# A change to a kernel

A Trainium2 kernel in raw Bass. Each change is traced through the code before it is run; then its result is given, and at the end why.

## The inputs

From the reference program:

~~~python
D_MODEL = 1024
BATCH = 1
SEQ = 512
DEPTH = 2
N_A_LAYERS = DEPTH // 2
N_B_LAYERS = DEPTH - N_A_LAYERS
D_FF = 4 * D_MODEL
NORM_EPS = 1e-6
NEG = -1e30
DIFF_HEAD_DIM = 64
DIFF_HEADS = D_MODEL // (2 * DIFF_HEAD_DIM)
Q_BLOCK = 128
REL_BUCKETS = 32
REL_MAX_DIST = 128
REL_HEADS = 2 * DIFF_HEADS
NSA_HEAD_DIM = 64
NSA_HEADS = D_MODEL // NSA_HEAD_DIM
NSA_KV_HEADS = 4
NSA_GROUP = NSA_HEADS // NSA_KV_HEADS
CMP_LEN = 32
CMP_STRIDE = 16
CMP_HIDDEN = 256
SLC_LEN = 64
SLC_TOPK = 16
SLC_FORCED_LOCAL = 2
FORCE_BONUS = 1e4
WINDOW = 512
NSA_Q_BLOCK = 32
NSA_IN_COLS = NSA_HEADS * NSA_HEAD_DIM + 3 * NSA_HEADS
KV_COLS = 6 * NSA_KV_HEADS * NSA_HEAD_DIM
N_A = DEPTH // 2
N_B = DEPTH - N_A
PLE_DIM = 256
EPS = 1e-6
ROPE_THETA = 10000.0
A_HEADS = 4
A_DQK = 128
A_DV = 256
A_QK = A_HEADS * A_DQK
A_VW = A_HEADS * A_DV
A_CONV = 4
A_CHUNK = 64
A_COLS = 2 * A_QK + 3 * A_VW + 2 * A_HEADS
B_KV_HEADS = 4
B_HD = 128
DILATED_GROUPS = ((128, 1), (512, 4), (2048, 16))
def setup_inputs(seed=0):
    out = dict(first_inputs(seed))
    for name, value in second_inputs(seed + 1).items():
        if name != "x":
            out[name + "_2"] = value
    return out
def setup_inputs(seed=0):
    import zlib
    import numpy as np
    out = dict(_drawn_inputs(seed))
    spreads = {}
    factors = {'attn_norm': 5.327,
     'mlp_norm': 2.79,
     'a_subln': 6.844,
     'kv_ada_b': 6.995,
     'kv_norm': 8.0,
     'cmp_pos': 4.37,
     'final_norm': 2.691,
     'norm_kv_2': 4.522,
     'knorm_2': 8.0,
     'norm_b_2': 4.578,
     'qnorm_b_2': 8.0,
     'ple_norm_2': 5.075}
    for name, (base, spread) in spreads.items():
        noise = np.random.default_rng([zlib.crc32(name.encode()), seed]).standard_normal(out[name].shape)
        drawn = base * np.exp(spread * noise) if base else spread * noise
        out[name] = __import__('jax').numpy.asarray(drawn.astype(out[name].dtype))
    for name, factor in factors.items():
        out[name] = (out[name] * factor).astype(out[name].dtype)
    return out
~~~

## The kernel

This version passes the check below. Parts that the changes do not touch are left out, as marked.

~~~python
import math
from contextlib import ExitStack
import numpy as np
import concourse.bass as bass
from concourse import mybir
F32 = mybir.dt.float32
F32R = mybir.dt.float32r
ALU = mybir.AluOpType
ACT = mybir.ActivationFunctionType
AX = mybir.AxisListType
P = 128
T = 512
D = 1024
KC = D // P
# ... lines 15 to 23 left out
SCALE = HD ** -0.5
# ... lines 25 to 32 left out
HALF0 = {}
_n = 0
for _name, _c in STREAM:
    HALF0[_name] = _n
# ... lines 37 to 43 left out
COL0 = {}
_n = 0
for _name, _c in COLS:
    COL0[_name] = _n
# ... lines 48 to 137 left out
def place(nc, ctx):
# ... lines 139 to 141 left out
    ctx.enter_context(nc.sbuf_tensor("arena", [P, size // 4], F32))
    K = 1024
    reg = {}
    at = 0
# ... lines 146 to 272 left out
def program(nc, d, out):
    ctx = ExitStack()
    with ctx:
        sb = place(nc, ctx)
        x, hH, hL, raw, wH, wL, tmp, rstd = (sb[n] for n in ("x", "hH", "hL", "raw", "wH", "wL", "tmp", "rstd"))
        cols, mods, ident, one = sb["cols"], sb["mods"], sb["ident"], sb["one"]
        bank = ctx.enter_context(nc.psum_tensor("bank", [P, 8, T], F32))
        fscr = nc.dram_tensor("bias_rows", (HEADS, 640), F32, kind="Internal").ap()
        sems = {}
        def sem(name):
            if name not in sems:
                sems[name] = ctx.enter_context(nc.semaphore(name))
            return sems[name]
        raw_in = [sem(f"raw_in{i}") for i in range(2)]
        w_hi, w_lo = sem("w_hi"), sem("w_lo")
        half_used = sem("half_used")
        acc_free = [sem(f"acc_free{i}") for i in range(2)]
        ada_in = [sem(f"ada_in{i}") for i in range(2)]
        ada_used = sem("ada_used")
        par_in, x_in = sem("par_in"), sem("x_in")
        sq_done, stat_mm, ln_done, rstd_done = sem("sq_done"), sem("stat_mm"), sem("ln_done"), sem("rstd_done")
        tmp_done, hf_done, h_hi, h_lo = sem("tmp_done"), sem("hf_done"), sem("h_hi"), sem("h_lo")
        ready = sem("ready")
        silu_e, cb_ready = sem("silu_e"), sem("cb_ready")
        mod_ready = sem("mod_ready")
# ... lines 298 to 301 left out
        def col(name, c=0):
            return cols[:, COL0[name] + c:COL0[name] + c + 1]
        def mod(c):
            return mods[:, c:c + 1]
        def hi(act, n):
            act.wait_ge(raw_in[n % 2], 16 * (n // 2 + 1))
            if n >= 2:
                act.wait_ge(half_used, n - 1)
            act.activation(wH[:, n % 2, :], raw[:, n % 2, :], ACT.Copy).then_inc(w_hi, 1)
        def lo(dve, n):
            dve.wait_ge(w_hi, n + 1)
            dve.tensor_tensor(wL[:, n % 2, :], raw[:, n % 2, :], wH[:, n % 2, :].bitcast(F32),
                              ALU.subtract).then_inc(w_lo, 1)
        def acc_wait(pe, a):
            if a >= 2:
                pe.wait_ge(acc_free[a % 2], 4 * (a // 2))
        def evac(eng, a, m):
            return bank[:, 4 * (a % 2) + m, :], acc_free[a % 2]
        def three(pe, o, l, r, start, stop):
            pe.matmul(o, l[0], r[0], start=start, stop=False)
            pe.matmul(o, l[0], r[1], start=False, stop=False)
            return pe.matmul(o, l[1], r[0], start=False, stop=stop)
# ... lines 324 to 378 stand in the diff
            for c in range(KC):
                if c + 2 < KC:
                    if c >= 1:
# ... lines 382 to 398 stand in the diff
        def xw_evac(a0):
            def w(eng, c):
# ... lines 401 to 409 stand in the diff
                dve.scalar_tensor_tensor(out=x[:, c0 + m, :], in0=o, scalar=gate(c0 + m), in1=x[:, c0 + m, :],
                                         op0=ALU.mult, op1=ALU.add).then_inc(freed, 1)
        def ada_sum(dve, slot, dst):
            return dve.tensor_tensor_reduce(slot, slot, sb["cb"][:, :], 1.0, 0.0, ALU.mult, ALU.add, dst)
        def ada_dve(dve, k, dst=None):
            j = k - ADA_FIRST
            dve.wait_ge(ada_in[j % 2], 16 * (j // 2 + 1))
            ada_sum(dve, sb["adab"][:, j % 2, :], mod(k) if dst is None else dst).then_inc(ada_used, 1)
# ... lines 418 to 428 left out
        block = ctx.enter_context(nc.Block())
        A_TILE = {"a_in": 0, "a_out": 6, "mlp0": 8, "kv": 24, "b_in": 27, "b_out": 29, "mlp1": 31, "m_in": 47,
# ... lines 431 to 544 left out
        def diff_act(act):
# ... lines 546 to 575 left out
            def tail(i, r):
                act.wait_ge(y_t, 2 * i + r + 1)
                act.activation(hH[:, 4 * r:4 * r + 4, i * P:(i + 1) * P],
                               bank[:, 7, :].rearrange("p (h q) -> p h q", h=4), ACT.Copy,
                               scale=one[:, 3:4]).then_inc(y_hi, 1)
# ... lines 581 to 594 left out
        hid_hi, hid_sq, hid_lo = sem("hid_hi"), sem("hid_sq"), sem("hid_lo")
        aH, aL, relu = sb["aH"], sb["aL"], sb["relu"]
        mst = sem("mst")
        def mlp_pe(pe, layer, hbase):
            n0, a0, b0 = HALF0[f"mlp{layer}"], A_TILE[f"mlp{layer}"], 4 * KC * layer
# ... lines 600 to 609 stand in the diff
                                pe.wait_ge(h_lo, hbase - KC + k + 1)
# ... lines 611 to 631 stand in the diff
                        act.wait_ge(hid_lo, g * 8 + (b0 + 4))
                    for m in range(4):
                        act.activation(relu[:, m, :], bank[:, 4 * st + m, :], ACT.Relu).then_inc(acc_free[st], 1)
# ... lines 635 to 672 stand in the diff
                for nn in range(8):
                    n = n0 + nn + 2
                    sp.wait_ge(w_lo, g * 8 + (n - 1))
                    sp.dma_start(raw[:, n % 2, :], d["wts"][bass.ds(g * 8 + n, 1)].rearrange("o p n -> (o p) n"))\
                        .then_inc(raw_in[n % 2], 16)
                    if layer == 0:
                        for r in range(2):
                            c = 2 * nn + r
                            sp.wait_ge(ada_used, g * 16 + (32 + c - 1))
# ... lines 682 to 687 stand in the diff
            dve.wait_ge(mod_ready, step + 1)
        def mod_scale(dve, c0, gain):
            g = COL0[gain[0]] + gain[1]
            dve.scalar_tensor_tensor(out=mods[:, c0:c0 + KC], in0=mods[:, c0:c0 + KC], scalar=1.0,
                                     in1=cols[:, g:g + KC], op0=ALU.add, op1=ALU.mult).then_inc(mod_ready, 1)
# ... lines 693 to 729 left out
        def act_first(act):
            for name, dst in (("cols", cols[:, :]), ("ident", ident[:, :]), ("oh", sb["oh"][:, :]),
# ... lines 732 to 734 left out
                else:
# ... lines 736 to 742 stand in the diff
                act.activation(sb["frow"][:, r * T:r * T + w], bank[0:HEADS, 6 + r, 0:w], ACT.Copy,
                               scale=1.0 / SCALE).then_inc(f_row, 1)
            act.wait_ge(lam_s, 2)
            act.activation(cc[:, 0, 2:4], cc[:, 0, 0:2], ACT.Exp).then_inc(lam_e, 1)
# ... lines 747 to 753 stand in the diff
                hi(act, 2 * a + 2)
                hi(act, 2 * a + 3)
                act.wait_ge(half_used, 2 * a + 2)
# ... lines 757 to 761 left out
                if a == 3:
                    for h in range(HEADS):
                        act.wait_ge(bt_mm, h + 1)
                        act.activation(sb["bt"][:, h, :], bank[:, h % 4, :], ACT.Copy).then_inc(bt_out, 1)
# ... lines 766 to 778 stand in the diff
                dve.memset(dst, value).then_inc(ready, 1)
            dve.memset(sb["mstage"][:, :], 0.0).then_inc(mst, 1)
            dve.wait_ge(silu_e, 1)
            ce, cb = sb["ce"][:, :], sb["cb"][:, :]
            dve.tensor_scalar(ce, ce, 1.0, None, ALU.add).then_inc(cb_ready, 1)
            dve.wait_ge(cb_ready, 1)
            dve.reciprocal(ce, ce).then_inc(cb_ready, 1)
# ... lines 786 to 791 stand in the diff
                    for r in range(2):
                        l = sb["lamb"]
                        dve.tensor_tensor_reduce(l[:, 2 * r, :], l[:, 2 * r, :], l[:, 2 * r + 1, :], 1.0, 0.0,
                                                 ALU.mult, ALU.add, cc[:, 0, r:r + 1]).then_inc(lam_s, 1)
# ... lines 796 to 802 left out
                for k in range(4):
                    ada_sum(dve, sb[f"ada{g // 2}"][:, 4 * (g % 2) + k, :], mod(4 * g + k)).then_inc(ada_pre, 1)
            lo(dve, 1)
# ... lines 806 to 812 stand in the diff
                ada_dve(dve, 17 + 2 * n)
            diff_dve(dve)
            dve.wait_ge(ada_used, 24)
# ... lines 816 to 832 stand in the diff
            pe.wait_ge(par_in, 96)
            pe.matmul(bank[0:HEADS, 6, :], sb["rb"][:, :], sb["oh"][:, 0:T], start=True, stop=True).then_inc(f_mm, 1)
            pe.matmul(bank[0:HEADS, 7, 0:P], sb["rb"][:, :], sb["oh"][:, T:640], start=True, stop=True).then_inc(f_mm, 1)
            for a in range(6):
# ... lines 837 to 845 left out
                tile_mm(pe, a, 2 * a, tok=a >= 4, hbase=0 if a == 0 else None)
# ... lines 847 to 854 stand in the diff
# ... lines 855 to 857 left out
        kv2, kd, vB, gx, gt, gate = (sb[n] for n in ("kv2", "kd", "vB", "gx", "gt", "gate"))
# ... lines 859 to 938 left out
        SCORED = [sum(len(x[3]) for x in UNITS[:u + 1]) for u in range(UN)]
# ... lines 940 to 1174 left out
        def sp_second(sp):
            for n in range(N_KV + 2, HALF0["mlp1"] + 2):
# ... lines 1177 to 1179 left out
                        sp.dma_start(sb[name].ap(), d[name]).then_inc(par3_in, 16)
# ... lines 1181 to 1189 stand in the diff
                hi(act, n + 3)
                act.wait_ge(half_used, n + 2)
                if a < 26:
                    spread(act, a, kv2 if a == 24 else kd, 1 if a == 24 else 0)
                else:
# ... lines 1195 to 1201 stand in the diff
            hi(act, N_C1)
            hi(act, N_C1 + 1)
# ... lines 1204 to 1220 left out
            act.activation(sB[0:48, 0, :], bank[0:48, 6, :], ACT.Copy).then_inc(g_e, 1)
            act.wait_ge(g_mm, 2)
            act.activation(gate[:, :, :, :].rearrange("p t h b -> p t (h b)"),
# ... lines 1224 to 1243 stand in the diff
            dve.wait_ge(par2_in, 64)
            for j in range(2):
                dve.wait_ge(ada_in[j], 16 * (ADA_ALL - ADA_FIRST) // 2)
            dve.wait_ge(acc_free[0], 4 * 13)
# ... lines 1248 to 1254 stand in the diff
            flat_dve(dve, 1)
            gelu_dve(dve, 0)
            lo(dve, N_C1)
# ... lines 1258 to 1279 left out
            dve.tensor_scalar(gate[:, :, :, :], gate[:, :, :, :], 1.0, None, ALU.add).then_inc(g_ready, 1)
            dve.wait_ge(g_ready, 1)
# ... lines 1282 to 1299 stand in the diff
            for a in (24, 25, 26):
                tile_mm(pe, a, N_KV + 2 * (a - 24), tok=a == 26, hbase=16 if a == 24 else None)
# ... lines 1302 to 1318 left out
            pe.wait_ge(acc_free[0], 4 * 15)
# ... lines 1320 to 1327 stand in the diff
        gm_hi, gm_lo, gg_mm = sem("gm_hi"), sem("gm_lo"), sem("gg_mm")
# ... lines 1329 to 1549 left out
        p_in, p_hi, p_lo, ple_x = (sem(n) for n in (
# ... lines 1551 to 1567 left out
        def ple_dve(dve, l, a, n):
# ... lines 1569 to 1579 left out
            for t in range(2):
# ... lines 1581 to 1584 left out
                for m in range(4):
# ... lines 1586 to 1591 stand in the diff
            pe.wait_ge(p_lo, l + 1)
            pe.wait_ge(w_lo, n + 5)
# ... lines 1594 to 1601 left out
        def sp_third(sp):
            for n in range(N_MI + 2, HALF0["kv2"] + 2):
                if n == N_MO + 2:
                    sp.wait_ge(y_lo, 16 + 8)
                    sp.dma_start(pF[:, :, :], d["p"][0]).then_inc(p_in, 16)
# ... lines 1607 to 1617 stand in the diff
                hi(act, n + 2)
                hi(act, n + 3)
                act.wait_ge(half_used, n + 2)
# ... lines 1621 to 1623 left out
                for m in range(4):
# ... lines 1625 to 1635 left out
                    else:
# ... lines 1637 to 1640 left out
                        act.activation(tmp[:, q % 3, :], o, ACT.Sigmoid).then_inc(zz_e, 1)
                if a == 54:
# ... lines 1643 to 1660 stand in the diff
            for a in range(47, 55):
                n = N_MI + 2 * (a - 47)
                lo(dve, n + 2)
# ... lines 1664 to 1674 left out
                for m in range(4):
# ... lines 1676 to 1678 left out
                    dve.tensor_tensor(zM[:, m, w], o, tmp[:, q % 3, :], ALU.mult).then_inc(freed, 1)
# ... lines 1680 to 1692 stand in the diff
            tile_mm(pe, 47, N_MI, hbase=40)
            for a in range(48, 55):
# ... lines 1695 to 1697 left out
                tile_mm(pe, a, N_MI + 2 * (a - 47), tok=a >= 49)
            pe.wait_ge(acc_free[0], 4 * 28)
            m_rows_pe(pe)
# ... lines 1701 to 1708 stand in the diff
            "rp", "hn_cp", "hn_sq", "hn_mm", "hn_ex", "hn_y"))
# ... lines 1710 to 1944 left out
        def act_fourth(act):
            def split2(a, n):
# ... lines 1947 to 1954 stand in the diff
            head_stat(act, 0)
# ... lines 1956 to 1962 stand in the diff
# ... lines 1963 to 1976 left out
# ... lines 1977 to 1984 stand in the diff
            for tab, g in (("rpK", "knorm"), ("rpQ", "qnorm")):
# ... lines 1986 to 1999 stand in the diff
                if t >= 2:
                    head_dve(dve, t - 1)
            lo(dve, N_DI + 8)
# ... lines 2003 to 2009 left out
# ... lines 2010 to 2019 stand in the diff
            tile_mm(pe, 61, N_K2, hbase=56)
            tile_mm(pe, 62, N_K2 + 2, tok=True)
# ... lines 2022 to 2031 left out
            for a in (67, 68):
# ... lines 2033 to 2045 stand in the diff
# ... lines 2046 to 2048 left out
            sp_fourth(sp)
# ... lines 2050 to 2061 stand in the diff
            dve_fourth(dve)
        @block.tensor
# ... lines 2064 to 2079 left out
~~~

## The check

Each version is built for the chip and then run in the instruction-level simulator with its race detector on. The run must end, and the outputs must be finite and agree with the reference within bounds. A version can fail by a data race, a semaphore race, a deadlock, NaN or inf, wrong values, a read of memory that it has not written, or a refusal by the build. The simulator fills memory that was never written with NaN and refuses most reads of bytes that still belong to an earlier tile. The race detector takes semaphore waits and drains, with what follows from them, as order. Queue order serves between TensorE's matmuls and transposes, except in the row-tile case below; on another engine it does not order a compute instruction's write after an earlier compute instruction's read, whatever the distance. It also counts as data races, when nothing orders them, two engines on one PSUM bank and 32-partition quadrant, reads included; two matmuls from different row tiles of one tiling mode into one bank and quadrant; and two Pool instructions in which different Q7 cores both read or both write the same 16 partitions, the cores being counted from each operand's start partition. A wait on an engine's compute instruction covers its earlier compute instructions. Most reads of SBUF or PSUM bytes last written under another tensor's name are refused, padding included.

## Change 1, to the kernel above

~~~diff
--- before.py
+++ after.py
@@ -324,55 +324,82 @@
         def wpart(s, k, c0, n, width=512):
             a = k * width + c0
             return wH[:, s, a:a + n], wL[:, s, a:a + n]
-        def tile_mm(pe, a, n0, xs=None, tok=False, hbase=None, between=None):
-            xh, xl = xs or (hH, hL)
+        def tile_mm(pe, a, n0, tok=False, hbase=None):
+            def block(j, kk, m):
+                s, k = (n0 + j) % 2, 4 * j + kk
+                if tok:
+                    l = (hH[:, k, m * P:(m + 1) * P], hL[:, k, m * P:(m + 1) * P])
+                    r = wpart(s, kk, 0, 512)
+                else:
+                    l, r = wpart(s, kk, m * P, P), (hH[:, k, :], hL[:, k, :])
+                return three(pe, bank[:, 4 * (a % 2) + m, :], l, r, k == 0, k == KC - 1)
             acc_wait(pe, a)
             for j in range(2):
                 pe.wait_ge(w_lo, n0 + j + 1)
-                s = (n0 + j) % 2
+                if j == 1 and a in DONE0:
+                    for m in range(4):
+                        for kk in range(4):
+                            last = block(j, kk, m)
+                        if m < 3:
+                            last.then_inc(m_done, 1)
+                    last.then_inc(half_used, 1)
+                    continue
                 for kk in range(4):
-                    k = 4 * j + kk
                     if hbase is not None:
-                        pe.wait_ge(h_lo, hbase + k + 1)
+                        pe.wait_ge(h_lo, hbase + 4 * j + kk + 1)
                     for m in range(4):
-                        o = bank[:, 4 * (a % 2) + m, :]
-                        if tok:
-                            l = (xh[:, k, m * P:(m + 1) * P], xl[:, k, m * P:(m + 1) * P])
-                            r = wpart(s, kk, 0, 512)
-                        else:
-                            l, r = wpart(s, kk, m * P, P), (xh[:, k, :], xl[:, k, :])
-                        last = three(pe, o, l, r, k == 0, k == KC - 1)
+                        last = block(j, kk, m)
                 last.then_inc(half_used, 1)
-                if j == 0 and between:
-                    between()
-        def stats_act(act, s, xwait, next_a, chunks=range(KC)):
+        DONE0 = {7: 0, 30: 15, 56: 30, 68: 33}
+        MLP_DONE0 = (3, 18)
+        m_done = sem("m_done")
+        def bank_done(eng, d0, m, used):
+            if m < 3:
+                eng.wait_ge(m_done, d0 + m + 1)
+            else:
+                eng.wait_ge(half_used, used)
+        sq_sum = sem("sq_sum")
+        def sq_slot(c):
+            return tmp[:, 0 if c == 0 else 1 + c % 2, :]
+        def sq_act(act, s, xwait, chunks):
             for c in chunks:
-                q = KC * s + c
                 xwait(act, c)
                 if c >= 3:
-                    act.wait_ge(stat_mm, q - 2)
-                act.activation(tmp[:, c % 3, :], x[:, c, :], ACT.Square).then_inc(sq_done, 1)
-            if c < KC - 1:
-                return
-            act.wait_ge(stat_mm, KC * s + KC)
+                    act.wait_ge(sq_sum, 6 * s + c - 2)
+                act.activation(sq_slot(c), x[:, c, :], ACT.Square).then_inc(sq_done, 1)
+        def sq_dve(dve, s, chunks):
+            for c in chunks:
+                dve.wait_ge(sq_done, KC * s + c + 1)
+                if c >= 2:
+                    dve.wait_ge(sq_sum, 6 * s + c - 1)
+                dve.tensor_tensor(sq_slot(0), sq_slot(0), sq_slot(c), ALU.add).then_inc(sq_sum, 1)
+        def stats_pe(pe, s, next_a):
+            acc_wait(pe, next_a)
+            if s == 0:
+                pe.wait_ge(ready, 4)
+            o = bank[:, 4 * (next_a % 2), :]
+            pe.wait_ge(sq_sum, 6 * s + 6)
+            pe.matmul(o, sb["mean"][:, :], sq_slot(0), start=True, stop=False)
+            pe.wait_ge(sq_done, KC * s + KC)
+            pe.matmul(o, sb["mean"][:, :], sq_slot(KC - 1), start=False, stop=True).then_inc(stat_mm, 1)
+        def rstd_act(act, s, next_a):
+            act.wait_ge(stat_mm, s + 1)
             act.activation(rstd[:, :], bank[:, 4 * (next_a % 2), :], ACT.Ln, bias=one[:, 1:2]).then_inc(ln_done, 1)
             act.wait_ge(ln_done, s + 1)
             act.activation(rstd[:, :], rstd[:, :], ACT.Exp, scale=-0.5).then_inc(rstd_done, 1)
-        def stats_pe(pe, s, next_a, chunks=range(KC)):
-            acc_wait(pe, next_a)
-            if s == 0:
-                pe.wait_ge(ready, 4)
-            for c in chunks:
-                pe.wait_ge(sq_done, KC * s + c + 1)
-                pe.matmul(bank[:, 4 * (next_a % 2), :], sb["mean"][:, :], tmp[:, c % 3, :],
-                          start=(c == 0), stop=(c == KC - 1)).then_inc(stat_mm, 1)
-        def apply_dve(dve, p, s):
+        def apply_dve(dve, p, s, scale, shift, mid=None):
             def product(c):
-                dve.tensor_tensor(tmp[:, c % 3, :], x[:, c, :], rstd[:, :], ALU.mult).then_inc(tmp_done, 1)
+                dve.scalar_tensor_tensor(out=tmp[:, c % 3, :], in0=x[:, c, :], scalar=scale(c), in1=rstd[:, :],
+                                         op0=ALU.mult, op1=ALU.mult).then_inc(tmp_done, 1)
             def rest(c):
                 dve.wait_ge(h_hi, KC * p + c + 1)
-                dve.tensor_tensor(hL[:, c, :], tmp[:, c % 3, :], hH[:, c, :].bitcast(F32),
-                                  ALU.subtract).then_inc(h_lo, 1)
+                if shift is None:
+                    dve.tensor_tensor(hL[:, c, :], tmp[:, c % 3, :], hH[:, c, :].bitcast(F32),
+                                      ALU.subtract).then_inc(h_lo, 1)
+                else:
+                    dve.scalar_tensor_tensor(out=hL[:, c, :], in0=tmp[:, c % 3, :], scalar=shift(c),
+                                             in1=hH[:, c, :].bitcast(F32), op0=ALU.add,
+                                             op1=ALU.subtract).then_inc(h_lo, 1)
             dve.wait_ge(rstd_done, s + 1)
             product(0)
             product(1)
@@ -382,17 +409,17 @@
                         dve.wait_ge(h_lo, KC * p + c)
                     product(c + 2)
                 rest(c)
-        def apply_act(act, p, scale, shift, free=None):
+                if c == 4 and mid:
+                    mid(dve)
+        def apply_act(act, p, shift, mid=None):
             for c in range(KC):
-                q = KC * p + c
-                act.wait_ge(tmp_done, q + 1)
-                b = shift(c) if shift else 0.0
-                act.activation(tmp[:, c % 3, :], tmp[:, c % 3, :], ACT.Identity, bias=b,
-                               scale=scale(c)).then_inc(hf_done, 1)
-                act.wait_ge(hf_done, q + 1)
-                if c == 0 and free:
-                    free(act)
-                act.activation(hH[:, c, :], tmp[:, c % 3, :], ACT.Copy).then_inc(h_hi, 1)
+                act.wait_ge(tmp_done, KC * p + c + 1)
+                if shift is None:
+                    act.activation(hH[:, c, :], tmp[:, c % 3, :], ACT.Copy).then_inc(h_hi, 1)
+                else:
+                    act.activation(hH[:, c, :], tmp[:, c % 3, :], ACT.Identity, bias=shift(c)).then_inc(h_hi, 1)
+                if c == 3 and mid:
+                    mid(act)
         EARLY, LATE = range(4), range(4, KC)
         def xw_loaded(eng, c):
             eng.wait_ge(x_in, 16)
@@ -401,9 +428,11 @@
                 a = a0 + c // 4
                 eng.wait_ge(acc_free[a % 2], 4 * (a // 2) + c % 4 + 1)
             return w
-        def residual_dve(dve, a, c0, gate):
+        def residual_dve(dve, a, c0, gate, each=None):
             for m in range(4):
                 o, freed = evac(dve, a, m)
+                if each:
+                    each(m)
                 if gate is None:
                     dve.tensor_tensor(x[:, c0 + m, :], o, x[:, c0 + m, :], ALU.add).then_inc(freed, 1)
                     continue
@@ -600,10 +629,22 @@
             with pe.Fori(0, 4) as g:
                 for q in range(4):
                     st = (a0 + q) % 2
+                    xs = (hH, hL) if q < 2 else (aH, aL)
+                    def block(j, kk, m):
+                        k = 4 * j + kk
+                        return three(pe, bank[:, 4 * st + m, :], wpart((n0 + j) % 2, kk, m * P, P),
+                                     (xs[0][:, k, :], xs[1][:, k, :]), k == 0, k == KC - 1)
                     pe.wait_ge(acc_free[st], g * 8 + 4 * ((a0 + q) // 2))
                     for j in range(2):
-                        nn = 2 * q + j
-                        pe.wait_ge(w_lo, g * 8 + (n0 + nn + 1))
+                        pe.wait_ge(w_lo, g * 8 + (n0 + 2 * q + j + 1))
+                        if q == 3 and j == 1:
+                            for m in range(4):
+                                for kk in range(4):
+                                    last = block(j, kk, m)
+                                if m < 3:
+                                    last.then_inc(m_done, 1)
+                            last.then_inc(half_used, 1)
+                            continue
                         for kk in range(4):
                             k = 4 * j + kk
                             if q == 0:
@@ -611,21 +652,30 @@
                             if q == 2:
                                 pe.wait_ge(hid_lo, g * 8 + (b0 + k + 1))
                             for m in range(4):
-                                xs = (hH, hL) if q < 2 else (aH, aL)
-                                last = three(pe, bank[:, 4 * st + m, :], wpart((n0 + nn) % 2, kk, m * P, P),
-                                             (xs[0][:, k, :], xs[1][:, k, :]), k == 0, k == KC - 1)
+                                last = block(j, kk, m)
                         last.then_inc(half_used, 1)
-        def mlp_act(act, layer):
+        def mlp_act(act, layer, s, next_a, finish):
             n0, a0, b0 = HALF0[f"mlp{layer}"], A_TILE[f"mlp{layer}"], 4 * KC * layer
-            with act.Fori(0, 4) as g:
+            def hi_ahead(g, n):
+                act.wait_ge(raw_in[n % 2], g * 64 + 16 * (n // 2 + 1))
+                act.wait_ge(half_used, g * 8 + (n - 1))
+                act.activation(wH[:, n % 2, :], raw[:, n % 2, :], ACT.Copy).then_inc(w_hi, 1)
+            def quarters(g, last):
                 for q in range(4):
-                    for j in range(2):
-                        n = n0 + 2 * q + j + 2
-                        act.wait_ge(raw_in[n % 2], g * 64 + 16 * (n // 2 + 1))
-                        act.wait_ge(half_used, g * 8 + (n - 1))
-                        act.activation(wH[:, n % 2, :], raw[:, n % 2, :], ACT.Copy).then_inc(w_hi, 1)
+                    if last and q == 3:
+                        sq_act(act, s, xw_evac(a0 + 14), EARLY)
+                        hi_ahead(g, n0 + 8)
+                        sq_act(act, s, xw_evac(a0 + 14), LATE)
+                        rstd_act(act, s, next_a)
+                        finish(lambda e: hi_ahead(g, n0 + 9))
+                        return
+                    hi_ahead(g, n0 + 2 * q + 2)
+                    hi_ahead(g, n0 + 2 * q + 3)
                     if q >= 2:
                         continue
+                    squares(g, q)
+            def squares(g, q):
+                if True:
                     st = (a0 + q) % 2
                     act.wait_ge(half_used, g * 8 + (n0 + 2 * q + 2))
                     if q == 1:
@@ -635,38 +685,74 @@
                     for m in range(4):
                         act.wait_ge(acc_free[st], g * 8 + (4 * ((a0 + q) // 2) + m + 1))
                         act.activation(aH[:, 4 * q + m, :], relu[:, m, :], ACT.Square).then_inc(hid_hi, 1)
-        def mlp_dve(dve, layer):
+            with act.Fori(0, 3) as g:
+                quarters(g, False)
+            quarters(3, True)
+        def mlp_dve(dve, layer, s, finish):
             n0, a0, b0 = HALF0[f"mlp{layer}"], A_TILE[f"mlp{layer}"], 4 * KC * layer
-            with dve.Fori(0, 4) as g:
-                def lo_ahead(n):
-                    dve.wait_ge(w_hi, g * 8 + (n + 1))
-                    dve.tensor_tensor(wL[:, n % 2, :], raw[:, n % 2, :], wH[:, n % 2, :].bitcast(F32),
-                                      ALU.subtract).then_inc(w_lo, 1)
+            def lo_ahead(g, n):
+                dve.wait_ge(w_hi, g * 8 + (n + 1))
+                dve.tensor_tensor(wL[:, n % 2, :], raw[:, n % 2, :], wH[:, n % 2, :].bitcast(F32),
+                                  ALU.subtract).then_inc(w_lo, 1)
+            def ada_sums(g, q):
+                for c in range(4 * q, 4 * q + 4):
+                    dve.wait_ge(ada_in[c % 2], g * 128 + 16 * ((32 + c) // 2 + 1))
+                    if c == 0:
+                        dve.wait_ge(mst, g + 1)
+                    ada_sum(dve, sb["adab"][:, c % 2, :], sb["mstage"][:, c:c + 1]).then_inc(ada_used, 1)
+            def ada_close(g, at):
+                dve.wait_ge(ada_used, g * 16 + 48)
+                dve.tensor_tensor(mods[:, at(48)], sb["mstage"][:, :], cols[:, at(COL0["ada_b"] + 48)],
+                                  ALU.add).then_inc(mst, 1)
+            def hidden(g, q):
+                for m in range(4):
+                    dve.wait_ge(hid_hi, g * 8 + (b0 + 4 * q + m + 1))
+                    dve.tensor_tensor(relu[:, m, :], relu[:, m, :], relu[:, m, :], ALU.mult).then_inc(hid_sq, 1)
+                for m in range(4):
+                    dve.wait_ge(hid_sq, g * 8 + (b0 + 4 * q + m + 1))
+                    dve.tensor_tensor(aL[:, 4 * q + m, :], relu[:, m, :], aH[:, 4 * q + m, :].bitcast(F32),
+                                      ALU.subtract).then_inc(hid_lo, 1)
+            def gate(c):
+                return mod(48 * layer + 40 + c)
+            def done(g, m):
+                if m < 3:
+                    dve.wait_ge(m_done, g * 3 + (MLP_DONE0[layer] + m + 1))
+                else:
+                    dve.wait_ge(half_used, g * 8 + (n0 + 8))
+            def quarters(g, last):
                 for q in range(4):
-                    lo_ahead(n0 + 2 * q + 2)
+                    if last and q == 3:
+                        if layer == 0:
+                            ada_sums(g, 3)
+                            ada_close(g, lambda b: slice(g * 16 + b, g * 16 + b + 16))
+                        lo_ahead(g, n0 + 8)
+                        def each(m):
+                            if m >= 2:
+                                sq_dve(dve, s, [m + 2])
+                            if m == 3:
+                                sq_dve(dve, s, [6])
+                            done(g, m)
+                        residual_dve(dve, a0 + 3, 4, gate, each)
+                        finish(lambda e: lo_ahead(g, n0 + 9))
+                        return
+                    lo_ahead(g, n0 + 2 * q + 2)
                     if layer == 0:
-                        for c in range(4 * q, 4 * q + 4):
-                            dve.wait_ge(ada_in[c % 2], g * 128 + 16 * ((32 + c) // 2 + 1))
-                            if c == 0:
-                                dve.wait_ge(mst, g + 1)
-                            ada_sum(dve, sb["adab"][:, c % 2, :], sb["mstage"][:, c:c + 1]).then_inc(ada_used, 1)
+                        ada_sums(g, q)
                     if q < 2:
-                        lo_ahead(n0 + 2 * q + 3)
-                        for m in range(4):
-                            dve.wait_ge(hid_hi, g * 8 + (b0 + 4 * q + m + 1))
-                            dve.tensor_tensor(relu[:, m, :], relu[:, m, :], relu[:, m, :], ALU.mult).then_inc(hid_sq, 1)
-                        for m in range(4):
-                            dve.wait_ge(hid_sq, g * 8 + (b0 + 4 * q + m + 1))
-                            dve.tensor_tensor(aL[:, 4 * q + m, :], relu[:, m, :], aH[:, 4 * q + m, :].bitcast(F32),
-                                              ALU.subtract).then_inc(hid_lo, 1)
+                        lo_ahead(g, n0 + 2 * q + 3)
+                        hidden(g, q)
                     else:
-                        dve.wait_ge(half_used, g * 8 + (n0 + 2 * q + 2))
-                        residual_dve(dve, a0 + q, 4 * (q - 2), lambda c: mod(48 * layer + 40 + c))
-                        lo_ahead(n0 + 2 * q + 3)
+                        if q == 2:
+                            dve.wait_ge(half_used, g * 8 + (n0 + 2 * q + 2))
+                        residual_dve(dve, a0 + q, 4 * (q - 2), gate, (lambda m: done(g, m)) if q == 3 else None)
+                        lo_ahead(g, n0 + 2 * q + 3)
+                        if last:
+                            sq_dve(dve, s, [1, 2, 3])
                 if layer == 0:
-                    dve.wait_ge(ada_used, g * 16 + 48)
-                    dve.tensor_tensor(mods[:, bass.ds(g * 16 + 48, 16)], sb["mstage"][:, :],
-                                      cols[:, bass.ds(g * 16 + (COL0["ada_b"] + 48), 16)], ALU.add).then_inc(mst, 1)
+                    ada_close(g, lambda b: bass.ds(g * 16 + b, 16))
+            with dve.Fori(0, 3) as g:
+                quarters(g, False)
+            quarters(3, True)
         def mlp_sp(sp, layer):
             n0 = HALF0[f"mlp{layer}"]
             with sp.Fori(0, 4) as g:
@@ -682,6 +768,14 @@
                             sp.dma_start(sb["adab"][:, c % 2, :],
                                          d["ada"][bass.ds(g * 16 + (48 + c), 1)].rearrange("o p n -> (o p) n"))\
                                 .then_inc(ada_in[c % 2], 16)
+        def second_tile(dve, s, a, gate, used):
+            def each(m):
+                if m >= 2:
+                    sq_dve(dve, s, [m + 2])
+                if m == 3:
+                    sq_dve(dve, s, [6])
+                bank_done(dve, DONE0[a], m, used)
+            residual_dve(dve, a, 4, gate, each)
         def mod_cols(dve, c0, n, step):
             dve.tensor_tensor(mods[:, c0:c0 + n], mods[:, c0:c0 + n], cols[:, COL0["ada_b"] + c0:COL0["ada_b"] + c0 + n],
                               ALU.add).then_inc(mod_ready, 1)
@@ -736,7 +830,8 @@
                     act.dma_start(dst, d[name]).then_inc(par_in, 16)
             act.wait_ge(cb_back, 16)
             act.activation(sb["ce"][:, :], sb["cb"][:, :], ACT.Exp, scale=-1.0).then_inc(silu_e, 1)
-            stats_act(act, 0, xw_loaded, 0)
+            sq_act(act, 0, xw_loaded, range(KC))
+            rstd_act(act, 0, 0)
             for r in range(2):
                 act.wait_ge(f_mm, r + 1)
                 w = (T, P)[r]
@@ -747,7 +842,7 @@
             hi(act, 0)
             hi(act, 1)
             act.wait_ge(mod_ready, 2)
-            apply_act(act, 0, lambda c: mod(8 + c), lambda c: mod(c))
+            apply_act(act, 0, lambda c: mod(c))
             act.wait_ge(f_out, 16)
             act.wait_ge(lam_ready, 2)
             for a in range(6):
@@ -766,13 +861,16 @@
             diff_act(act)
             hi(act, 14)
             hi(act, 15)
-            stats_act(act, 1, xw_evac(6), 8, EARLY)
+            sq_act(act, 1, xw_evac(6), EARLY)
             hi(act, 16)
-            hi(act, 17)
-            stats_act(act, 1, xw_evac(6), 8, LATE)
+            sq_act(act, 1, xw_evac(6), LATE)
+            rstd_act(act, 1, 8)
             act.wait_ge(mod_ready, 5)
-            apply_act(act, 1, lambda c: mod(32 + c), lambda c: mod(24 + c))
-            mlp_act(act, 0)
+            apply_act(act, 1, lambda c: mod(24 + c), lambda e: hi(e, 17))
+            def finish(mid):
+                act.wait_ge(mod_ready, 8)
+                apply_act(act, 2, lambda c: mod(96 + c), mid)
+            mlp_act(act, 0, 2, 24, finish)
         def dve_first(dve):
             for dst, value in ((sb["mean"][:, :], 1.0 / D), (one[:, 1:2], EPS), (sb["rb"][32:33, :], NEG),
                                (one[:, 0:1], 0.0)):
@@ -786,6 +884,7 @@
             dve.wait_ge(cb_ready, 2)
             dve.tensor_tensor(cb, cb, ce, ALU.mult).then_inc(cb_ready, 1)
             dve.wait_ge(cb_ready, 3)
+            sq_dve(dve, 0, range(1, 7))
             for g in range(4):
                 if g == 3:
                     dve.wait_ge(par_in, 96)
@@ -806,7 +905,7 @@
             dve.wait_ge(ada_pre, 16)
             mod_cols(dve, 0, 16, 0)
             mod_scale(dve, 8, ("attn_norm", 0))
-            apply_dve(dve, 0, 0)
+            apply_dve(dve, 0, 0, lambda c: mod(8 + c), lambda c: mod(c))
             for n in range(12):
                 lo(dve, n + 2)
                 ada_dve(dve, 16 + 2 * n)
@@ -816,17 +915,28 @@
             mod_cols(dve, 16, 24, 2)
             mod_scale(dve, 32, ("mlp_norm", 0))
             dve.wait_ge(cb_back, 32)
-            for a in (6, 7):
-                lo(dve, 2 * a + 2)
-                for k in range(4):
-                    ada_dve(dve, 40 + 4 * (a - 6) + k)
-                dve.wait_ge(half_used, 2 * a + 2)
-                residual_dve(dve, a, 4 * (a - 6), lambda c: mod(16 + c))
-                lo(dve, 2 * a + 3)
+            lo(dve, 14)
+            for k in range(4):
+                ada_dve(dve, 40 + k)
+            dve.wait_ge(half_used, 14)
+            residual_dve(dve, 6, 0, lambda c: mod(16 + c))
+            lo(dve, 15)
+            sq_dve(dve, 1, [1, 2, 3])
+            for k in range(4, 8):
+                ada_dve(dve, 40 + k)
             dve.wait_ge(ada_used, 32)
             mod_cols(dve, 40, 8, 4)
-            apply_dve(dve, 1, 1)
-            mlp_dve(dve, 0)
+            lo(dve, 16)
+            second_tile(dve, 1, 7, lambda c: mod(16 + c), 16)
+            apply_dve(dve, 1, 1, lambda c: mod(32 + c), lambda c: mod(24 + c), lambda e: lo(e, 17))
+            def finish(mid):
+                dve.wait_ge(mst, 5)
+                mod_scale(dve, 104, ("kv_norm", 0))
+                mod_scale(dve, 56, ("attn_norm", 8))
+                mod_scale(dve, 80, ("mlp_norm", 8))
+                dve.wait_ge(mod_ready, 8)
+                apply_dve(dve, 2, 2, lambda c: mod(104 + c), lambda c: mod(96 + c), mid)
+            mlp_dve(dve, 0, 2, finish)
         def pe_first(pe):
             stats_pe(pe, 0, 0)
             pe.wait_ge(ready, 4)
@@ -847,8 +957,8 @@
             diff_pe(pe)
             pe.wait_ge(y_lo, 8)
             tile_mm(pe, 6, 12)
-            tile_mm(pe, 7, 14, between=lambda: stats_pe(pe, 1, 8, EARLY))
-            stats_pe(pe, 1, 8, LATE)
+            tile_mm(pe, 7, 14)
+            stats_pe(pe, 1, 8)
             mlp_pe(pe, 0, 16)
         N_KV, N_C0, N_B0, N_C1, N_B1 = (HALF0[n] for n in ("kv", "cmp0", "b_in0", "cmp1", "b_in1"))
         kv_ev, f_ff, f_lo = sem("kv_ev"), sem("f_ff"), sem("f_lo")
@@ -1181,9 +1291,6 @@
                 load_half(sp, n)
             mlp_sp(sp, 1)
         def act_second(act):
-            stats_act(act, 2, xw_evac(22), 24)
-            act.wait_ge(mod_ready, 8)
-            apply_act(act, 2, lambda c: mod(104 + c), lambda c: mod(96 + c))
             for a in (24, 25, 26):
                 n = N_KV + 2 * (a - 24)
                 hi(act, n + 2)
@@ -1195,7 +1302,7 @@
                     for m in range(4):
                         o, freed = evac(act, a, m)
                         act.activation(vB[:, m, :], o, ACT.Copy).then_inc(freed, 1)
-            apply_act(act, 3, lambda c: mod(56 + c), lambda c: mod(48 + c))
+            apply_act(act, 3, lambda c: mod(48 + c))
             hi(act, N_B0)
             hi(act, N_B0 + 1)
             gelu_act(act, 0, N_B0)
@@ -1224,20 +1331,16 @@
                            bank[:, 7, 0:NT * 48].rearrange("p (t n) -> p t n", t=NT), ACT.Exp, scale=-1.0)\
                 .then_inc(g_e, 1)
             nsa_act(act)
-            for a in (29, 30):
-                n = HALF0["b_out"] + 2 * (a - 29)
-                hi(act, n + 2)
-                hi(act, n + 3)
-                stats_act(act, 3, xw_evac(29), 31, EARLY if a == 29 else LATE)
-            apply_act(act, 4, lambda c: mod(80 + c), lambda c: mod(72 + c))
-            mlp_act(act, 1)
-            stats_act(act, 4, xw_evac(45), 47)
+            n = HALF0["b_out"]
+            hi(act, n + 2)
+            hi(act, n + 3)
+            sq_act(act, 3, xw_evac(29), EARLY)
+            hi(act, n + 4)
+            sq_act(act, 3, xw_evac(29), LATE)
+            rstd_act(act, 3, 31)
+            apply_act(act, 4, lambda c: mod(72 + c), lambda e: hi(e, n + 5))
+            mlp_act(act, 1, 4, 47, norms_act_third)
         def dve_second(dve):
-            dve.wait_ge(mst, 5)
-            mod_scale(dve, 104, ("kv_norm", 0))
-            mod_scale(dve, 56, ("attn_norm", 8))
-            mod_scale(dve, 80, ("mlp_norm", 8))
-            apply_dve(dve, 2, 2)
             for n in range(N_KV + 2, N_KV + 6):
                 lo(dve, n)
             dve.memset(gx[:, :, :, :], 0.0).then_inc(vb_set, 1)
@@ -1248,7 +1351,7 @@
             flat_dve(dve, 0)
             lo(dve, N_KV + 6)
             lo(dve, N_KV + 7)
-            apply_dve(dve, 3, 2)
+            apply_dve(dve, 3, 2, lambda c: mod(56 + c), lambda c: mod(48 + c))
             lo(dve, N_B0)
             lo(dve, N_B0 + 1)
             dve.wait_ge(half_used, N_B0)
@@ -1282,18 +1385,16 @@
             dve.reciprocal(gate[:, :, :, :], gate[:, :, :, :]).then_inc(g_ready, 1)
             dve.wait_ge(g_ready, 2)
             nsa_dve(dve)
-            for a in (29, 30):
-                n = HALF0["b_out"] + 2 * (a - 29)
-                lo(dve, n + 2)
-                dve.wait_ge(half_used, n + 2)
-                residual_dve(dve, a, 4 * (a - 29), lambda c: mod(64 + c))
-                lo(dve, n + 3)
-            apply_dve(dve, 4, 3)
-            mlp_dve(dve, 1)
-            dve.wait_ge(rstd_done, 5)
-            for c in range(KC):
-                dve.scalar_tensor_tensor(out=x[:, c, :], in0=x[:, c, :], scalar=col("final_norm", c), in1=rstd[:, :],
-                                         op0=ALU.mult, op1=ALU.mult).then_inc(f_norm, 1)
+            n = HALF0["b_out"]
+            lo(dve, n + 2)
+            dve.wait_ge(half_used, n + 2)
+            residual_dve(dve, 29, 0, lambda c: mod(64 + c))
+            lo(dve, n + 3)
+            sq_dve(dve, 3, [1, 2, 3])
+            lo(dve, n + 4)
+            second_tile(dve, 3, 30, lambda c: mod(64 + c), n + 4)
+            apply_dve(dve, 4, 3, lambda c: mod(80 + c), lambda c: mod(72 + c), lambda e: lo(e, n + 5))
+            mlp_dve(dve, 1, 4, norms_dve_third)
         f_norm, par3_in = sem("f_norm"), sem("par3_in")
         def pe_second(pe):
             stats_pe(pe, 2, 24)
@@ -1320,8 +1421,8 @@
             nsa_pe(pe)
             pe.wait_ge(y_lo, 8 + 8)
             tile_mm(pe, 29, HALF0["b_out"])
-            tile_mm(pe, 30, HALF0["b_out"] + 2, between=lambda: stats_pe(pe, 3, 31, EARLY))
-            stats_pe(pe, 3, 31, LATE)
+            tile_mm(pe, 30, HALF0["b_out"] + 2)
+            stats_pe(pe, 3, 31)
             mlp_pe(pe, 1, 40)
             stats_pe(pe, 4, 47)
         N_MI, N_MO, N_G0, N_P0 = (HALF0[n] for n in ("m_in", "m_out", "ple0g", "ple0p"))
@@ -1586,6 +1687,8 @@
                     c = 4 * t + m
                     dve.wait_ge(acc_free[(a + 2 + t) % 2], 4 * ((a + 2 + t) // 2) + m + 1)
                     dve.tensor_tensor(x[:, c, :], x[:, c, :], sg[:, c, :], ALU.add).then_inc(ple_x, 1)
+                if l == 0:
+                    sq_dve(dve, 7, ([1, 2], [3, 4, 5, 6])[t])
         def ple_pe(pe, l, a, n, hbase):
             tile_mm(pe, a, n, hbase=hbase)
             tile_mm(pe, a + 1, n + 2)
@@ -1607,11 +1710,23 @@
                     for name in ("rope", "dmask"):
                         sp.dma_start(sb[name].ap(), d[name]).then_inc(par3_in, 16)
                 load_half(sp, n)
+        def norms_act_third(mid):
+            sq_act(act_eng[0], 5, lambda e, c: e.wait_ge(f_norm, c + 1), range(KC))
+            rstd_act(act_eng[0], 5, 47)
+            apply_act(act_eng[0], 5, None, mid)
+        def norms_dve_third(mid):
+            dve = dve_eng[0]
+            dve.wait_ge(rstd_done, 5)
+            for c in range(KC):
+                dve.scalar_tensor_tensor(out=x[:, c, :], in0=x[:, c, :], scalar=col("final_norm", c), in1=rstd[:, :],
+                                         op0=ALU.mult, op1=ALU.mult).then_inc(f_norm, 1)
+                if c >= 2:
+                    sq_dve(dve, 5, [c - 1])
+            dve.wait_ge(f_norm, KC)
+            apply_dve(dve, 5, 5, lambda c: col("norm_a", c), None, mid)
         def act_third(act):
             act.wait_ge(par3_in, 32)
             act.activation(sb["gmH"][:, :, :], sb["gm"][:, :, :], ACT.Copy).then_inc(gm_hi, 1)
-            stats_act(act, 5, lambda e, c: e.wait_ge(f_norm, c + 1), 47)
-            apply_act(act, 5, lambda c: col("norm_a", c), None)
             act.preload_act_table_set("sigmoid_and_others")
             for a in range(47, 55):
                 n = N_MI + 2 * (a - 47)
@@ -1643,18 +1758,18 @@
                     act.preload_act_table_set(EXP_LN)
                     m_rows_act(act)
             m_core_act(act)
-            for a in (55, 56):
-                n = N_MO + 2 * (a - 55)
-                hi(act, n + 2)
-                hi(act, n + 3)
-                stats_act(act, 6, xw_evac(55), 57, EARLY if a == 55 else LATE)
-            apply_act(act, 6, lambda c: col("ple_norm", c), None)
+            hi(act, N_MO + 2)
+            hi(act, N_MO + 3)
+            sq_act(act, 6, xw_evac(55), EARLY)
+            hi(act, N_MO + 4)
+            sq_act(act, 6, xw_evac(55), LATE)
+            rstd_act(act, 6, 57)
+            apply_act(act, 6, None, lambda e: hi(e, N_MO + 5))
             ple_act(act, 0, 57, N_G0)
         def dve_third(dve):
             dve.wait_ge(gm_hi, 1)
             dve.tensor_tensor(sb["gmL"][:, :, :], sb["gm"][:, :, :], sb["gmH"][:, :, :].bitcast(F32),
                               ALU.subtract).then_inc(gm_lo, 1)
-            apply_dve(dve, 5, 5)
             dve.memset(sb["ones"][:, :], 1.0).then_inc(xc0, 1)
             dve.memset(vM[:, :, :, 256:257], 1.0).then_inc(xc0, 1)
             dve.wait_ge(xc0, 2)
@@ -1680,13 +1795,14 @@
             for a in (53, 54):
                 dve.wait_ge(acc_free[a % 2], 4 * (a // 2) + 4)
             m_core_dve(dve)
-            for a in (55, 56):
-                n = N_MO + 2 * (a - 55)
-                lo(dve, n + 2)
-                dve.wait_ge(half_used, n + 2)
-                residual_dve(dve, a, 4 * (a - 55), None)
-                lo(dve, n + 3)
-            apply_dve(dve, 6, 6)
+            lo(dve, N_MO + 2)
+            dve.wait_ge(half_used, N_MO + 2)
+            residual_dve(dve, 55, 0, None)
+            lo(dve, N_MO + 3)
+            sq_dve(dve, 6, [1, 2, 3])
+            lo(dve, N_MO + 4)
+            second_tile(dve, 6, 56, None, N_MO + 4)
+            apply_dve(dve, 6, 6, lambda c: col("ple_norm", c), None, lambda e: lo(e, N_MO + 5))
             ple_dve(dve, 0, 57, N_G0)
         def pe_third(pe):
             stats_pe(pe, 5, 47)
@@ -1701,8 +1817,8 @@
             m_core_pe(pe)
             pe.wait_ge(y_lo, 16 + 8)
             tile_mm(pe, 55, N_MO)
-            tile_mm(pe, 56, N_MO + 2, between=lambda: stats_pe(pe, 6, 57, EARLY))
-            stats_pe(pe, 6, 57, LATE)
+            tile_mm(pe, 56, N_MO + 2)
+            stats_pe(pe, 6, 57)
             ple_pe(pe, 0, 57, N_G0, 48)
         N_K2, N_DI, N_DO, N_G1 = (HALF0[n] for n in ("kv2", "d_in", "d_out", "ple1g"))
         rp, hn_cp, hn_sq, hn_mm, hn_ex, hn_y = (sem(n) for n in (
@@ -1947,8 +2063,9 @@
                 hi(act, n + 2)
                 hi(act, n + 3)
                 act.wait_ge(half_used, n + 2)
-            stats_act(act, 7, lambda e, c: e.wait_ge(ple_x, c + 1), 61)
-            apply_act(act, 7, lambda c: col("norm_kv", c), None)
+            sq_act(act, 7, lambda e, c: e.wait_ge(ple_x, c + 1), range(KC))
+            rstd_act(act, 7, 61)
+            apply_act(act, 7, None)
             split2(61, N_K2)
             head_copy(act, 0)
             split2(62, N_K2 + 2)
@@ -1956,7 +2073,7 @@
             for m in range(4):
                 o, freed = evac(act, 62, m)
                 act.activation(vD[:, m, :], o, ACT.Copy).then_inc(freed, 1)
-            apply_act(act, 8, lambda c: col("norm_b", c), None)
+            apply_act(act, 8, None)
             split2(63, N_DI)
             head_copy(act, 1)
             split2(64, N_DI + 2)
@@ -1977,8 +2094,9 @@
             d_act(act)
             hi(act, N_DO + 2)
             hi(act, N_DO + 3)
-            stats_act(act, 8, xw_evac(67), 69)
-            apply_act(act, 9, lambda c: col("ple_norm", 8 + c), None)
+            sq_act(act, 8, xw_evac(67), range(KC))
+            rstd_act(act, 8, 69)
+            apply_act(act, 9, None)
             ple_act(act, 1, 69, N_G1)
         def dve_fourth(dve):
             dve.wait_ge(par3_in, 64)
@@ -1986,14 +2104,14 @@
                 for j in range(2):
                     dve.tensor_scalar(sb[tab][:, j, :], sb["rope"][:, j, :], col(g + "_s" * j), None, ALU.mult)\
                         .then_inc(rp, 1)
-            apply_dve(dve, 7, 7)
+            apply_dve(dve, 7, 7, lambda c: col("norm_kv", c), None)
             dve.wait_ge(rp, 4)
             lo(dve, N_K2 + 2)
             lo(dve, N_K2 + 3)
             lo(dve, N_K2 + 4)
             lo(dve, N_K2 + 5)
             head_dve(dve, 0)
-            apply_dve(dve, 8, 7)
+            apply_dve(dve, 8, 7, lambda c: col("norm_b", c), None)
             for t in range(1, 4):
                 lo(dve, N_DI + 2 * t)
                 lo(dve, N_DI + 2 * t + 1)
@@ -2010,10 +2128,11 @@
             d_dve(dve)
             lo(dve, N_DO + 2)
             lo(dve, N_DO + 3)
-            for a in (67, 68):
-                dve.wait_ge(half_used, N_DO + a - 66)
-                residual_dve(dve, a, 4 * (a - 67), None)
-            apply_dve(dve, 9, 8)
+            dve.wait_ge(half_used, N_DO + 1)
+            residual_dve(dve, 67, 0, None)
+            sq_dve(dve, 8, [1, 2, 3])
+            second_tile(dve, 8, 68, None, N_DO + 2)
+            apply_dve(dve, 9, 8, lambda c: col("ple_norm", 8 + c), None)
             ple_dve(dve, 1, 69, N_G1)
         def pe_fourth(pe):
             stats_pe(pe, 7, 61)
@@ -2033,13 +2152,16 @@
                 n = N_DO + a - 67
                 acc_wait(pe, a)
                 pe.wait_ge(w_lo, n + 1)
-                for k in range(4):
-                    for m in range(4):
+                for m in range(4):
+                    for k in range(4):
                         last = three(pe, bank[:, 4 * (a % 2) + m, :], wpart(n % 2, k, m * P, P),
                                      (hH[:, k, :], hL[:, k, :]), k == 0, k == 3)
+                    if a == 68 and m < 3:
+                        last.then_inc(m_done, 1)
                 last.then_inc(half_used, 1)
             stats_pe(pe, 8, 69)
             ple_pe(pe, 1, 69, N_G1, 72)
+        act_eng, dve_eng = [], []
         @block.sync
         def _(sp):
             sp_first(sp)
@@ -2050,12 +2172,14 @@
         @block.scalar
         def _(act):
             act.preload_act_table_set(EXP_LN)
+            act_eng.append(act)
             act_first(act)
             act_second(act)
             act_third(act)
             act_fourth(act)
         @block.vector
         def _(dve):
+            dve_eng.append(dve)
             dve_first(dve)
             dve_second(dve)
             dve_third(dve)
~~~

### Trace

1. Hunks in order.
 - `tile_mm` loses `xs`/`between`. For tiles 7, 30, 56 and 68 the second half runs bank by bank, with the new `m_done`.
 - Statistics split: `sq_act` writes tmp slots, `sq_dve` sums into slot 0 (new `sq_sum`), `stats_pe` issues two matmuls, and `rstd_act` waits `stat_mm` at s+1.
 - `apply_dve` takes scale and shift, reading `mods`/`cols` on VectorE. `apply_act` loses its scale pass and `hf_done`, and gains `mid`.
 - `residual_dve` gains `each`.
 - `mlp_pe` and `mlp_dve` use `m_done`; `mlp_act` and `mlp_dve` peel the last trip, and call `finish`.
 - `second_tile` is added. The act/dve/pe first to fourth sequences are rearranged around these: norms 2 and 5 move into the peeled trips, and `ple_dve` sums for s=7.
 - pe_fourth's inner loops swap. `act_eng` and `dve_eng` are added.

2. `m_done` counts. Tile 7 gives 3 (base 0). mlp0 gives 3 per trip, so 3 to 15. Tile 30 uses base 15, mlp1 runs 18 to 30, tile 56 uses base 30 and tile 68 base 33. `DONE0` and `MLP_DONE0` name exactly these bases. For m=3 the wait is on `half_used`: 16 for tile 7, `n + 4` for 30, `N_MO + 4` for 56, `N_DO + 2` for 68. Only TensorE increments either one. VectorE reads bank 4·st+m after that bank's last matmul, while TensorE is on another bank. This holds.

3. tmp slots. `sq_slot` gives c=0 slot 0, odd c slot 2, even c slot 1. Could ScalarE overwrite a square that is not yet summed? At c=3 it waits `sq_sum` 6s+1 (c=1 summed, slot 2), at c=4 6s+2, at c=7 6s+5. On VectorE, `dve.wait_ge(sq_sum, 6 * s + c - 1)` orders each sum after the one before. TensorE waits 6s+6 for slot 0 and `sq_done` 8s+8 for slot 2. The next writers of tmp come after `stat_mm` through `rstd_done`. Closed.

4. Does the `each` pattern deadlock? Before m=2 VectorE sums c=4, which needs ScalarE's square of c=4, which needs residual m=0, already issued. Before m=3 it sums 5 and 6, which need residuals m=1 and m=2. ScalarE's c=7 needs residual m=3 and `sq_sum` 6s+5. The chain moves forward. In the peeled mlp trip `hi_ahead(g, n0 + 8)` waits `half_used` n0+7 (absolute +24), which TensorE reaches with `lo` n0+6. That `lo` was done at q=2. No cycle.

5. `lo(dve, 16)` before `second_tile`: it waits `w_hi` 17, and ScalarE's `hi(act, 16)` waits `half_used` 15, so slot 0 has been consumed. `hi` 17 sits after c=3 of the apply and waits 16. SP's load of half 18 waits `w_lo` 17. Closed.

6. Now the moved operand. Formerly ScalarE read `mod(8 + c)` as its scale, after `act.wait_ge(mod_ready, 2)`. Now VectorE reads it: `dve.scalar_tensor_tensor(out=tmp[:, c % 3, :], in0=x[:, c, :], scalar=scale(c), in1=rstd[:, :]`. Who writes those bytes, and what orders the read? In `dve_first`:
 `mod_cols(dve, 0, 16, 0)`
 `mod_scale(dve, 8, ("attn_norm", 0))`
 `apply_dve(dve, 0, 0, lambda c: mod(8 + c), lambda c: mod(c))`.
 `mod_cols` increments `mod_ready` to 1 and waits for 1. `mod_scale` then rewrites `mods[:, 8:16]` and increments to 2. The printed definition ends in `.then_inc(mod_ready, 1)` and takes no step to wait on. The lines after it are left out.

7. What waits stand between that write and the first read? `apply_dve` opens with `dve.wait_ge(rstd_done, s + 1)`, that is 1. The second increment on that path is the Exp in `rstd_act(act, 0, 0)`. It depends on `stat_mm`, `sq_sum`, `sq_done`, `x_in` and `ready`; none of those follows `mod_scale`. ScalarE's own `act.wait_ge(mod_ready, 2)` comes later in its queue than that Exp. So `rstd_done` at 1 carries nothing about `mod_scale`.

8. First trips at p=0: `product(0)` reads `mods[:, 8]` and `product(1)` reads `mods[:, 9]`. At c=0 `product(2)` is issued before `rest(0)`, so it reads `mods[:, 10]`. All three come before any wait on `h_hi`. From `rest(0)` on, `h_hi` ≥ 1 follows ScalarE's wait on `mod_ready` 2, so `product(3)` and later are covered. Three reads therefore stand behind a write with queue order alone. The Trainium skill's VectorE page ("VectorE: DVE Perf Modes") states that the drain does not make a same-engine read-after-write safe, and that a `[P,1]` scalar operand just written is read stale. On VectorE the check takes only waits and drains, with what follows from them, as order.

9. The same question at the other applies. p=1: `mod_cols(dve, 40, 8, 4)` waits `mod_ready` 5, which covers the scale of columns 32 to 39. p=2: `dve.wait_ge(mod_ready, 8)` stands before the apply. p=3 and p=4 read columns 56 and 80, covered by that 8. p=5 to 9 read `cols` parameters and not `mods`. Only p=0 is bare.

10. The rest, briefly. `norms_dve_third` waits `f_norm` KC before re-reading x. `ada_close` at g=3 writes mods 96 to 111. In `ple_dve` the sums for s=7 wait on ScalarE reaching `act_fourth`; the t-loop lines that could interfere are left out, and nothing printed shows a cycle. tmp reuse in apply: `product(c + 2)` waits `h_lo` KC·p+c, which covers both readers of slot (c−1)%3.

11. Weighing. The counts, slots and waits of the new statistics and of `m_done` agree. The one uncovered access is VectorE's read of `mods[:, 8:11]` right after `mod_scale` at p=0. It is on every schedule and near the start of the kernel. The forecast is a reported data race between `mod_scale` and the first products; stale scales giving wrong values would be the second form of the same fault.

Verdict before the run: it fails with a data race (chance of passing: 6 in 100).

### Result

The version failed with a data race.

~~~text
RaceCondition: Single-core race (core 0)
READ(mods_58) without proper synchronization with prior op WRITE(mods_58) which is DVE instruction #57, but this READ is only synchronized with DVE instructions through #56.
Prior Instruction I-3488 : DVE TensorScalarPtr wait:S[mod_ready]>=1 out=[dt.float32@mods_58_set+8:[[112, 128], [1, 8]]] in=[dt.float32@mods_58_set+8:[[112, 128], [1, 8]], 1, dt.float32@cols_57_set:[[247, 128], [1, 8]]] op0=AluOpType.add reverse0=False op1=AluOpType.mult reverse1=False apply_transpose=False is_tensor_scalar_addr=False is_scalar_tensor_tensor=True is_tensor_tensor_scan=False negate_second_output=False  update:S[mod_ready]++1
Current Instruction I-3490 : DVE TensorScalarPtr wait:S[rstd_done]>=1 out=[dt.float32@tmp_55_set:[[1536, 128], [1, 512]]] in=[dt.float32@x_49_set:[[4096, 128], [1, 512]], dt.float32@mods_58_set+8:[[112, 128], [1, 1]], dt.float32@rstd_56_set:[[512, 128], [1, 512]]] op0=AluOpType.mult reverse0=False op1=AluOpType.mult reverse1=False apply_transpose=False is_tensor_scalar_addr=False is_scalar_tensor_tensor=True is_tensor_tensor_scan=False negate_second_output=False  update:S[tmp_done]++1
~~~

## Trying a fix

Steps 6 to 8 found this fault. Instruction #57, I-3488, is `mod_scale(dve, 8, ("attn_norm", 0))`; it waits `mod_ready` 1 and raises it to 2. I-3490 is a first product reading `mods` from column 8, waiting only `rstd_done` 1. VectorE needs its own wait for `mod_ready` 2 there.

~~~diff
--- before.py
+++ after.py
@@ -906,4 +906,5 @@
             mod_cols(dve, 0, 16, 0)
             mod_scale(dve, 8, ("attn_norm", 0))
+            dve.wait_ge(mod_ready, 2)
             apply_dve(dve, 0, 0, lambda c: mod(8 + c), lambda c: mod(c))
             for n in range(12):
~~~

The wait for `mod_ready` 2 counts both VectorE increments, so all products of the first apply follow `mod_scale`. Both increments precede the wait in the queue, so it cannot deadlock and changes no count. The later applies have waits for 5 or 8, or read `cols`. The remaining risk is a second fault hidden behind this early stop, most likely in the peeled trips or in the sums placed in `ple_dve`, whose surroundings are partly left out. Chance of passing: 77 in 100.

The patched version passed the check.

The run confirms that the wait for `mod_ready` 2 closes the race and that no second fault lay behind it in the simulator; the patched version was not run on a chip. It cures the fault and keeps the whole change. It gives up only the overlap of `product(0)` with the end of `mod_scale`, which the data dependency forbids anyway. No other printed apply reads `mods` without a wait that covers the writer; those at p=5 to 9 read `cols` and need no wait for `mod_ready`.

## Why change 1 failed

The deciding rule comes from the check's own order and the VectorE page: issue order on that engine does not make a read after a write safe. In the earlier kernel `product` read only `x` and `rstd`; ScalarE read `mod(8 + c)`, after `act.wait_ge(mod_ready, 2)`.

A chip would likely be harmed. The page reports stale `[P,1]` scalar operands when the next op reads them without a semaphore, measured after other writers; this pair was not run. One intervening op removed the staleness there, so `product(0)` is the most exposed read.

The trace in hindsight. Steps 7 and 8 decided it, and both hold. Step 1 is wrong on tile 68, without effect on the forecast: that tile does not go through `tile_mm`, and `pe_fourth` issues it as a single half of four k blocks, whose swapped loops raise `m_done`. Recounted: the `m_done` bases 0, 3, 15, 18, 30 and 33, the `mod_ready` steps 1 to 5, and `h_lo` against the tmp slots all agree. Step 6 noted left-out lines after the definition of `mod_scale`; the message settles that doubt. Step 10's left-out lines in `ple_dve` stay unseen, though the patched version passed the check.

To carry over. When the read of an operand moves from another engine to the VectorE queue that writes it, check that a semaphore wait or a drain, or what follows from them, orders the writer before the first read; the other engine's wait does not move with it.
